# A change to a kernel

A Trainium2 kernel in Tile for eight cores. Each change is traced through the code before it is run; then its result is given, and at the end why.

## The inputs

From the reference program:

~~~python
D_MODEL = 1024
BATCH = 1
SEQ = 1024
DEPTH = 1
D_SSM = D_MODEL // 2
SSM_GROUP = 16
N_SSM_GROUPS = D_SSM // SSM_GROUP
SSM_STATE = 64
HEAD_DIM = 64
D_ATTN = D_MODEL - D_SSM
N_HEADS = D_ATTN // HEAD_DIM
N_KV_HEADS = 2
GQA = N_HEADS // N_KV_HEADS
D_KV = N_KV_HEADS * HEAD_DIM
D_IN = D_SSM + D_ATTN + 6 * D_KV + 3 * N_HEADS
CMP_BLOCK = 32
CMP_STRIDE = 16
SEL_BLOCK = 64
SEL_TOPK = 16
N_LOCAL_BLOCKS = 2
WINDOW = 512
Q_BLOCK = 128
N_BUCKETS = 32
MAX_DISTANCE = 128
N_GROUPS = 4
EXPERTS_PER_GROUP = 8
TOPK_EXPERT = 2
D_EXPERT = D_MODEL // 4
EPS = 1e-6
NEG = -1e30
BIG = 1e9
kernel_name = 'hymba_s5_nsa_hier_moe_block'
~~~

The reference program's inputs, by name, type and shape, before any split over the cores:

~~~text
x: bfloat16 [1, 1024, 1024]
norm1_g: bfloat16 [1, 1024]
norm2_g: bfloat16 [1, 1024]
final_g: bfloat16 [1024]
w_in: bfloat16 [1, 1024, 1816]
w_out: bfloat16 [1, 1024, 1024]
ssm_a_re: bfloat16 [1, 32, 64]
ssm_a_im: bfloat16 [1, 32, 64]
ssm_b_re: bfloat16 [1, 32, 64, 16]
ssm_b_im: bfloat16 [1, 32, 64, 16]
ssm_c_re: bfloat16 [1, 32, 16, 64]
ssm_c_im: bfloat16 [1, 32, 16, 64]
ssm_d: bfloat16 [1, 32, 16]
ssm_log_dt: bfloat16 [1, 32]
ssm_w_glu: bfloat16 [1, 512, 1024]
cmp_pos: bfloat16 [1, 2, 32, 64]
cmp_w1: bfloat16 [1, 2, 32, 64, 64]
cmp_w2: bfloat16 [1, 2, 64, 64]
rel_bias: bfloat16 [32, 8]
router_g_w: bfloat16 [1, 1024, 4]
router_g_b: bfloat16 [1, 4]
router_e_w: bfloat16 [1, 4, 1024, 8]
router_e_b: bfloat16 [1, 4, 8]
exp_w_gate: bfloat16 [1, 4, 8, 1024, 256]
exp_w_up: bfloat16 [1, 4, 8, 1024, 256]
exp_w_down: bfloat16 [1, 4, 8, 256, 1024]
~~~

## The kernel

This version passes the check below. Parts that the changes do not touch are left out, as marked.

~~~python
import itertools
import math
import numpy as np
import ml_dtypes
import concourse.bass as bass
import concourse.tile as tile
from concourse import mybir
F32 = mybir.dt.float32
BF = mybir.dt.bfloat16
FP16 = mybir.dt.float16
I32 = mybir.dt.int32
U32 = mybir.dt.uint32
ALU = mybir.AluOpType
ACT = mybir.ActivationFunctionType
AX = mybir.AxisListType
FILL = (0, 0, 1, 1, 0, 0, 1, 1, 1, 1, 1, 1, 1, 1, 1, 1, 0)
GROUPS = [list(range(8))]
CORES = ("core_a", "core_b", "hbm")
NEG = 1.0e30
CAP = 48
SHARE = {name: names[0] for names in (
    ("w_in", "eg"), ("skv", "ed"), ("wout", "every"), ("w1", "oneh"), ("sq", "sq2", "sq3"),
    ("xg", "x2"), ("sF", "x2g"), ("sqq", "h2_hl"), ("rqq", "x1"), ("qT", "h2_T"),
    ("sph", "sys", "y1_hl", "eyo0"), ("srn", "sg_x", "y1_T", "eyo1"), ("sE", "yg_hl", "exg0"), ("sft", "yg_T", "exg1"),
    ("sT", "yat_hl", "exg2"), ("sET", "cmo", "yat_T", "exg3"), ("sug", "sgl", "yk0"), ("sU", "hb", "yk1"), ("sW", "sg_y", "ra", "fin"),
    ("sR", "cT"), ("sX", "ce"),
    ("xh", "zt"), ("kvT0", "eyo2"), ("kvT1", "eyo3"), ("su", "y1"), ("xl", "g2"), ("u", "gf"),
) for name in names}
GC = math.sqrt(2.0 / math.pi)
def input_shard_spec():
    return {
        "x": (None, CORES, None),
        "ssm_a_re": (None, CORES, None),
        "ssm_a_im": (None, CORES, None),
        "ssm_b_re": (None, CORES, None, None),
        "ssm_b_im": (None, CORES, None, None),
        "ssm_c_re": (None, CORES, None, None),
        "ssm_c_im": (None, CORES, None, None),
        "ssm_d": (None, CORES, None),
        "ssm_log_dt": (None, CORES),
        "rel_bias": (None, CORES),
        "exp_w_gate": (None, ("core_a", "core_b"), "hbm", None, None),
        "exp_w_up": (None, ("core_a", "core_b"), "hbm", None, None),
        "exp_w_down": (None, ("core_a", "core_b"), "hbm", None, None),
    }
def _bucket(n):
    n = np.maximum(n, 0)
    nf = np.maximum(n, 1).astype(np.float32)
    large = 16 + (np.log(nf / 16) / math.log(8.0) * 16).astype(np.int32)
    return np.where(n < 16, n, np.minimum(large, 31))
def _constants():
    c = {}
    b16 = ml_dtypes.bfloat16
    eye = np.eye(128, dtype=np.float32)
    c["eye_b"] = eye.astype(b16)
    c["eye_h"] = eye.astype(np.float16)
    c["eye_f"] = np.concatenate([eye, np.zeros((128, 128), np.float32)], 1)
    c["shift_b"] = np.concatenate([eye, np.zeros((128, 128), np.float32)], 1).astype(b16)
    c["rev_b"] = eye[::-1].copy().astype(b16)
    rev119 = np.zeros((128, 128), np.float32)
    rev119[:119, :119] = np.eye(119)[::-1]
    c["rev119_b"] = rev119.astype(b16)
    k = np.arange(128)
    c["tri_b"] = (k[:, None] < k[None, :]).astype(b16)
    c["wmask_b"] = np.where(k[None, :] <= k[:, None], NEG, 0.0).astype(b16)
    d = np.arange(128)
    oh = np.zeros((32, 128), np.float32)
    oh[_bucket(d), d] += 1.0
    oh[31, :] -= 1.0
    c["oh_b"] = np.concatenate([-oh, -oh[:, ::-1]], 1).astype(b16)
    base = np.where(np.arange(2048) < 1023, NEG, 0.0).astype(np.float32)
    base = np.concatenate([base, np.where(np.arange(512) >= 256, NEG, 0.0).astype(np.float32)])
    c["base_f"] = base[None, :]
    jj = np.concatenate([np.arange(7, -1, -1), np.arange(1, 9)]).astype(np.float32)
    row = np.concatenate([jj, np.arange(128), np.arange(128)]).astype(np.float32)
    c["ramp_f"] = np.broadcast_to(row[None], (128, row.size)).copy()
    sel = np.zeros((16, 128), np.float32)
    sel[np.arange(16), 112 + np.arange(16)] = 1.0
    c["seld_f"] = np.concatenate([sel, np.eye(16, dtype=np.float32)], 1)
    small = np.zeros((128, 128), np.float32)
    small[:, 0:32] = np.arange(32)[None]
    e = np.arange(32)
    small[:, 32:64] = ((e % 4 // 2 * 8 + e // 4) * CAP)[None]
    small[:, 74] = 0.0
    small[:, 75] = 4096.0
    small[:, 64:72] = np.arange(8)[None]
    small[:, 72] = (np.arange(128) >= 31)
    small[:, 73] = np.arange(128)
    c["small_f"] = small
    vals = np.zeros((128, 2, 8, 4, 2), np.float32)
    vals[:, 0, :, :, 0] = np.arange(128)[:, None, None]
    vals[:, 1, :, :, 0] = (np.arange(8) * 128)[None, :, None]
    vals[:, 1, :, :, 1] = (np.arange(8) * CAP)[None, :, None] - 4096
    c["vals_b"] = vals.reshape(128, 128).astype(b16)
    c["iota_b"] = np.broadcast_to(np.arange(128)[None], (128, 128)).astype(b16).copy()
    return c
def _pack(names, c, dtype):
    where, parts, at = {}, [], 0
    for n in names:
        a = c[n]
        full = np.zeros((128, a.shape[1]), a.dtype)
        full[:a.shape[0]] = a
        where[n] = (at, at + a.shape[1])
        at += a.shape[1]
        parts.append(full)
    return np.concatenate(parts, 1).astype(dtype), where
def kernel(tc, ins, outs):
    _Kernel(tc, ins, outs).run()
class _Kernel:
    dbg = None
    def __init__(self, tc, ins, outs):
        self.tc, self.nc, self.ins, self.outs = tc, tc.nc, ins, outs
    def t(self, name, shape, dt=F32, **kw):
        if name in SHARE:
            kw["tag"] = SHARE[name]
        return self.sb.tile(shape, dt, name=name, **kw)
    def dump(self, name, ap):
        if self.dbg is not None:
            self.dbg(self.nc, name, ap)
    def tt(self, eng, out, a, b, op):
        return eng.tensor_tensor(out=out, in0=a, in1=b, op=op)
    def stt(self, out, a, s, b, op0, op1, **kw):
        return self.nc.vector.scalar_tensor_tensor(out=out, in0=a, scalar=s, in1=b, op0=op0, op1=op1, **kw)
    def a2a(self, out_ap, in_ap, shared, **kw):
        tc = self.tc
        with tc.collective(replica_groups=GROUPS, shared_outs=[shared], sems=1) as cc:
            inc = cc.remote_dma_broadcast_einops(out_ap, in_ap, remote_sem=cc.sems[0], **kw)
            cc.wait_inc(cc.sems[0], inc, acquire=[shared])
    def rsqrt_mean(self, out, ssq):
        nc = self.nc
        v = self.t(f"rs{self.uid()}", [128, 1])
        nc.vector.tensor_scalar(out=v[:], in0=ssq, scalar1=1.0 / 1024, scalar2=1e-6, op0=ALU.mult, op1=ALU.add)
        nc.gpsimd.tensor_tensor(out=out, in0=v[:], in1=self.mhalf[:], op=ALU.pow)
    _n = 0
    def uid(self):
        _Kernel._n += 1
        return _Kernel._n
    def run(self):
        tc = self.tc
        with tc.sbuf_pool(name="sb", bufs=1) as sb, tc.psum_pool(name="ps", bufs=1) as ps:
            self.sb, self.ps = sb, ps
            self.load()
            with tc.manual_schedule(engines={mybir.EngineType.PE}):
                self.project_in()
                self.tables()
                self.project()
                side = itertools.chain(self.ssm_prep(), self.ssm(), self.compress(), self.compressed(), self.glu())
                next(side)
                next(side)
                self.turn(side)
                self.attention(side)
                self.mix()
                self.route()
                self.experts()
                self.finish()
    def ps_s(self, shape=(128, 1024), dt=F32):
        return self.ps.tile(list(shape), dt, name="pss", tag="s", bufs=2)
    def ps_t(self, shape=(128, 8, 128), dt=BF):
        return self.ps.tile(list(shape), dt, name="pst", tag="tp", bufs=2)
    def ps_m(self, shape=(128, 512), dt=F32):
        return self.ps.tile(list(shape), dt, name="psm", tag="m", bufs=1)
    _x = 0
    def ps_x(self, shape=(128, 512), dt=F32):
        self._x += 1
        return (self.ps_m, self.ps_o)[self._x % 2](shape, dt)
    def ps_o(self, shape=(128, 512), dt=F32):
        return self.ps.tile(list(shape), dt, name="pso", tag="o", bufs=1)
    def load(self):
        nc, ins = self.nc, self.ins
        sy, gp = nc.sync, nc.gpsimd
        self.x = self.t("x", [128, 1024], BF)
        sy.dma_start(out=self.x[:], in_=ins["x"][0])
        consts = _constants()
        self.base = consts["base_f"]
        b16 = ml_dtypes.bfloat16
        self.c = {}
        def pack(name, names, np_dt, dt, eng):
            arr, where = _pack(names, consts, np_dt)
            d = nc.inline_tensor(arr, name="cst_" + name)
            tl = self.t("c_" + name, list(arr.shape), dt)
            eng.dma_start(out=tl[:], in_=d[:, :])
            for n, (lo, hi) in where.items():
                self.c[n] = tl[:, lo:hi]
        pack("b0", ("shift_b", "oh_b"), b16, BF, sy)
        self.c["eye_b"] = self.c["shift_b"][:, 0:128]
        g1 = self.t("g1", [128, 8], BF)
        sy.dma_start(out=g1[:], in_=ins["norm1_g"][0].rearrange("(k p) -> p k", p=128))
        self.g1 = g1
        ac = nc.scalar
        self.are = self.t("are", [128, 2], BF)
        self.aim = self.t("aim", [128, 2], BF)
        self.ldt = self.t("ldt", [128, 2], BF)
        for b in range(2):
            ac.dma_start(out=self.ldt[b * 64:(b + 1) * 64, :],
                         in_=ins["ssm_log_dt"][0].rearrange("(a b) -> b a", b=2)[b:b + 1, :].to_broadcast([64, 2]))
        for tl, n in ((self.are, "ssm_a_re"), (self.aim, "ssm_a_im")):
            ac.dma_start(out=tl[:], in_=ins[n][0].rearrange("(a b) p -> (b p) a", b=2))
        pack("f0", ("ramp_f", "seld_f"), np.float32, F32, sy)
        w = self.t("w_in", [128, 8, 1816], BF)
        wsrc = ins["w_in"][0].rearrange("(k p) c -> p k c", p=128)
        sy.dma_start(out=w[:, :, 1024:1536], in_=wsrc[:, :, 1024:1536])
        self.sb_b = self.t("sb_b", [128, 2, 2, 16], BF)
        for i, n in enumerate(("ssm_b_re", "ssm_b_im")):
            sy.dma_start(out=self.sb_b[:, :, i, :], in_=ins[n][0].rearrange("(a b) p h -> (b p) a h", b=2))
        self.sb_c = self.t("sb_c", [16, 2, 4, 64], BF)
        for i, n in enumerate(("ssm_c_re", "ssm_c_im")):
            sy.dma_start(out=self.sb_c[:, i], in_=ins[n][0].rearrange("g h p -> h g p"))
        self.dd = self.t("dd", [16, 4], BF)
# ... lines 209 to 214 left out
        td = nc.dram_tensor("t_dram", [2560], F32)
# ... lines 216 to 236 left out
    def behind(self, inst, first):
        self.tc.add_manual_dep(getattr(inst, "ins", inst), getattr(first, "ins", first).name,
                               mybir.DependencyInfo(mybir.DependencyClass.Sync, mybir.DependencyReason.DATA), reason="late load")
        return inst
    def load_w1(self, first):
        self.w1 = self.t("w1", [128, 32, 2, 64], BF)
        for r in range(2):
            for i in range(2):
                self.behind(self.nc.sync.dma_start(out=self.w1[r * 64:(r + 1) * 64, :, i],
                                                   in_=self.ins["cmp_w1"][0, i].rearrange("l d e -> d l e")), first)
    def load_late(self, first):
        nc, ins = self.nc, self.ins
        sy = nc.sync
        chain = [first, first]
        def ld(out, in_):
            chain.append(self.behind(sy.dma_start(out=out, in_=in_), chain[-2]))
# ... lines 253 to 283 left out
        self.ybuf = [nc.dram_tensor(f"yb_dram{h}", [8 * CAP, 1024], BF) for h in range(2)]
# ... lines 285 to 295 left out
    def project_in(self):
        nc, tc = self.nc, self.tc
        V, S, G, PE = nc.vector, nc.scalar, nc.gpsimd, nc.tensor
# ... lines 299 to 311 left out
        S.copy(out=xh[:], in_=xg[:])
# ... lines 313 to 319 left out
    def project(self):
        nc, tc = self.nc, self.tc
        V, S, G, PE = nc.vector, nc.scalar, nc.gpsimd, nc.tensor
        rstd, xh, xl = self.pj
        def mm(out, lo, n):
            for k in range(8):
                PE.matmul(out, xh[:, k, :], self.w_in[:, k, lo:lo + n], start=k == 0, stop=False)
            for k in range(8):
                PE.matmul(out, xl[:, k, :], self.w_in[:, k, lo:lo + n], start=False, stop=k == 7)
# ... lines 329 to 331 left out
        def spread(z, t0, t1):
            zz = z[:, 0:(t1 - t0) * 128].rearrange("p (t k d) -> p k t d", k=2, d=64)
            for k in range(2):
                S.activation(skv[:, k, 0, t0:t1, 0, :], zz[:, k], ACT.Copy, scale=rstd[:])
                self.stt(skv[:, k, 0, t0:t1, 1, :], zz[:, k], rstd[:], skv[:, k, 0, t0:t1, 0, :], ALU.mult, ALU.subtract)
            n = (t1 - t0) * 128
            src = [skv[:, k, 0, t0:t1].rearrange("p t l d -> p (t l d)").unsqueeze(1) for k in range(2)]
            dst = [skv[:, k, 1:4, t0:t1].rearrange("p j t l d -> p j (t l d)") for k in range(2)]
            V.tensor_copy(out=dst[0], in_=src[0].to_broadcast([128, 3, n]))
            S.copy(out=dst[1][:, 0:1], in_=src[1])
            V.tensor_copy(out=dst[1][:, 1:2], in_=src[1])
            G.tensor_copy(out=dst[1][:, 2:3], in_=src[1])
# ... lines 344 to 361 left out
        S.copy(out=qv[:, :, 3, :], in_=qv[:, :, 2, :])
# ... lines 363 to 370 left out
        ud = nc.dram_tensor("u_dram", [1024, 64], F32)
        pat = "R p S f -> S p R f"
        with tc.collective(replica_groups=GROUPS, shared_outs=[self.rkv[:], self.rqg[:], ud[:, :]], sems=3) as cc:
            n0 = cc.remote_dma_broadcast_einops(self.rkv[:].rearrange("p r t l d -> p r (t l d)"), skv[:].rearrange("p k j t l d -> p (k j) (t l d)"),
                                                remote_sem=cc.sems[0], rearrange=pat)
            n1 = cc.remote_dma_broadcast_einops(self.rqg[:], sq_[:], remote_sem=cc.sems[1], rearrange=pat)
            n2 = cc.remote_dma_broadcast_einops(ud[:, :].rearrange("(r p) f -> r p f", p=128), su[:], remote_sem=cc.sems[2], rearrange="R p S f -> S R p f")
            cc.wait_inc(cc.sems[0], n0, acquire=[self.rkv[:]])
            cc.wait_inc(cc.sems[1], n1, acquire=[self.rqg[:]])
            cc.wait_inc(cc.sems[2], n2, acquire=[ud[:, :]])
        self.rq = self.rqg[:, :, 0:256].rearrange("p r (a d) -> p r a d", a=4)
        self.tt(V, self.rg[:], self.rqg[:, :, 256:260], self.rqg[:, :, 260:264], ALU.add)
# ... lines 383 to 388 left out
    def ssm_prep(self):
        nc = self.nc
        V, S, G, PE = nc.vector, nc.scalar, nc.gpsimd, nc.tensor
# ... lines 392 to 407 left out
        MAGIC = 12582912.0
# ... lines 409 to 416 left out
        L = self.t("sL", [128, 2, 2, 16])
        self.tt(V, L[:], tr[:, :, :, 0:16], mag[:].unsqueeze(2).to_broadcast([128, 2, 2, 16]), mul)
        LI, LR = L[:, :, 0], L[:, :, 1]
# ... lines 420 to 449 left out
        E = self.t("sE", [128, 2, 2, 8, 16])
# ... lines 451 to 468 left out
        C = self.t("sC", [128, 2, 2, 16])
        V.tensor_copy(out=C[:], in_=cps[:])
        CN = self.t("sCN", [128, 2, 16])
        V.tensor_scalar(out=CN[:], in0=C[:, 1], scalar1=-1.0, scalar2=None, op0=mul)
        F = self.t("sF", [128, 2, 2, 2, 8, 16])
        G.memset(F[:], 0.0)
        ft = self.t("sft", [128, 2, 2, 8, 16])
        for a in range(2):
# ... lines 477 to 479 left out
            cn = CN[:, a].unsqueeze(1).to_broadcast(sh)
            for i, (p, r, op) in enumerate(((cr, cn, add), (cn, cr, sub))):
                self.tt(V, ft[:, a, 0], lr, p, mul)
                self.tt(V, ft[:, a, 1], li, r, mul)
# ... lines 484 to 486 left out
        CZ = self.t("sCZ", [128, 2, 2, 2, 16], BF)
# ... lines 488 to 495 left out
        EH = self.t("sEH", [128, 2, 2, 2, 128], BF)
# ... lines 497 to 506 left out
        K = self.t("sK", [128, 3, 64], BF)
# ... lines 508 to 518 left out
        T = self.t("sT", [128, 4, 8, 16])
# ... lines 520 to 525 left out
        ET = self.t("sET", [128, 2, 2, 128])
        V.tensor_copy(out=ET[:], in_=ep[:])
        self.s_state = (tr, mag, F, T, ET)
    def ssm(self):
        nc = self.nc
        V, S, G, PE = nc.vector, nc.scalar, nc.gpsimd, nc.tensor
# ... lines 532 to 539 left out
        U = self.t("sU", [128, 4, 128])
# ... lines 541 to 549 left out
        W = self.t("sW", [128, 2, 2, 128])
        X = self.t("sX", [128, 2, 2, 129])
# ... lines 552 to 559 left out
        R = self.t("sR", [128, 2, 2, 128])
# ... lines 561 to 582 left out
        yd = nc.dram_tensor("y_dram", [128, 512], F32)
        self.a2a(yd[:, :].rearrange("(c t) (r f) -> c t r f", t=8, r=8), ys[:].rearrange("p t g h -> p t (g h)"), yd[:, :],
                 rearrange="R (S c) t f -> S c t R f")
        self.y1 = self.t("y1", [128, 512])
        nc.gpsimd.dma_start(out=self.y1[:], in_=yd[:, :])
    def gelu(self, out, in_, shape, nm):
        S = self.nc.scalar
        a = self.t(nm + "_x", shape)
        b = self.t(nm + "_y", shape)
        S.activation(a[:], in_, ACT.Copy, scale=0.5)
        self.stt(b[:], in_, 0.08943, a[:], ALU.mult, ALU.mult)
        self.stt(b[:], b[:], 1.0, in_, ALU.add, ALU.mult)
        S.activation(b[:], b[:], ACT.Tanh, scale=GC)
        self.stt(out, b[:], 1.0, a[:], ALU.add, ALU.mult)
    def tables(self):
        nc = self.nc
        V, PE = nc.vector, nc.tensor
# ... lines 600 to 604 left out
        td = self.td
        nc.sync.dma_start(out=td[1023:1151].unsqueeze(0), in_=row[:, 0:128])
        nc.sync.dma_start(out=td[2176:2304].unsqueeze(0), in_=row[:, 128:256])
        near = self.t("near", [128, 256])
        far = self.t("farc", [119, 128])
        nc.sync.dma_start(out=near[:], in_=bass.AP(td, 2048, [[1, 128], [1, 256]]))
        nc.sync.dma_start(out=far[:], in_=bass.AP(td, 0, [[16, 119], [1, 128]]))
        self.near = self.t("nearb", [128, 2, 256], BF)
        self.cbias = self.t("cbias", [119, 2, 128], BF)
# ... lines 614 to 616 left out
    def tr8(self, dst, src, eng):
        p = self.ps_t()
        for r in range(8):
            self.nc.tensor.transpose(p[:, r, :], src(r), self.c["eye_b"][:])
        if eng is self.nc.scalar:
            eng.copy(out=dst, in_=p[:].rearrange("p r c -> p (r c)"))
        else:
            eng.tensor_copy(out=dst, in_=p[:].rearrange("p r c -> p (r c)"))
    def turn(self, side):
        nc = self.nc
        V, S = nc.vector, nc.scalar
        self.kvT = [self.t(f"kvT{i}", [128, 1024], BF) for i in range(4)]
        self.ksT, self.kwT = self.kvT[2], self.kvT[3]
        self.qT = self.t("qT", [128, 2, 1024], BF)
        for n, (i, tns) in enumerate(((2, 2), (3, 4))):
            self.tr8(self.kvT[i][:], lambda r: self.rkv[:, r, tns].rearrange("p l d -> p (l d)"), (V, S)[n % 2])
        next(side)
        for i in range(2):
            self.tr8(self.qT[:, i], lambda r: self.rq[:, r, 2 * i:2 * i + 2].rearrange("p l d -> p (l d)"), (V, S)[i])
        next(side)
    def compress(self):
        nc = self.nc
        V, S, G, PE = nc.vector, nc.scalar, nc.gpsimd, nc.tensor
# ... lines 640 to 675 left out
    def scores(self, s, b0, b1, q, keys, more):
        PE = self.nc.tensor
        qs = slice(q * 128, q * 128 + 128)
        PE.matmul(s[:, b0 * 128:b1 * 128], self.qT[:, 0, qs], keys, start=True, stop=False)
        for lo, hi, l, r in more:
            PE.matmul(s[:, lo * 128:hi * 128], l, r, start=False, stop=False)
        PE.matmul(s[:, b0 * 128:b1 * 128], self.qT[:, 1, qs], keys, start=False, stop=True)
    def attention(self, between):
        nc = self.nc
        V, S, G, PE = nc.vector, nc.scalar, nc.gpsimd, nc.tensor
# ... lines 686 to 695 left out
        def first(i):
# ... lines 697 to 711 left out
            m = self.sb.tile([128, 1], F32, name="am", tag="am", bufs=4)
            V.tensor_reduce(out=m[:], in_=s[:, 0:n], axis=AX.X, op=ALU.min)
            pr = self.sb.tile([128, 1024], FP16, name="apr", tag="apr", bufs=3)
            S.activation(pr[:, 0:n], s[:, 0:n], ACT.Exp, bias=m[:], scale=-1.0, accum_out=den[:, q, 1 + br:2 + br])
            st[i] = (pr, k0, nb)
        def second(i):
            pr, k0, nb = st[i]
            pt = self.ps_t(dt=FP16)
            for b in range(nb):
                PE.transpose(pt[:, b, :], pr[:, b * 128:(b + 1) * 128], c["eye_h"][:])
            pT = self.sb.tile([128, 8, 128], FP16, name="apT", tag="apT", bufs=2)
            S.copy(out=pT[:, 0:nb], in_=pt[:, 0:nb])
            st[i] = (pT, k0, nb)
        def third(i):
# ... lines 726 to 735 left out
            w = self.sb.tile([128, 2], F32, name="aw", tag="aw", bufs=3)
# ... lines 737 to 756 left out
    def compressed(self):
        nc = self.nc
        V, S, G, PE = nc.vector, nc.scalar, nc.gpsimd, nc.tensor
# ... lines 760 to 795 left out
    def split_T(self, src, n, nm, strided=False):
        nc = self.nc
        V, S = nc.vector, nc.scalar
        hl = self.t(nm + "_hl", [128, 2, n * 128], BF)
        S.copy(out=hl[:, 0], in_=src)
        self.tt(V, hl[:, 1], src, hl[:, 0], ALU.subtract)
        T = self.t(nm + "_T", [128, 2, n, 128], BF)
# ... lines 803 to 812 left out
    def glu(self):
        nc = self.nc
        V, S, G, PE = nc.vector, nc.scalar, nc.gpsimd, nc.tensor
# ... lines 816 to 829 left out
    def mix(self):
        nc = self.nc
        V, S, G, PE = nc.vector, nc.scalar, nc.gpsimd, nc.tensor
        ygT = self.ygT
        ra = self.t("ra", [128, 8, 64])
        self.a2a(ra[:], self.ya[:], ra[:], rearrange="R p S f -> S p R f")
        acc = [self.ps_m(), self.ps_o()]
        for i, T in enumerate((ygT, None)):
            if i == 1:
                T, _ = self.split_T(ra[:].rearrange("p r f -> p (r f)"), 4, "yat")
# ... lines 840 to 849 left out
        self.hT = self.t("h2_T", [128, 2, 8, 128], BF)
        for n in range(2):
            w = slice(n * 512, n * 512 + 512)
            self.tt(V, self.x1[:, w], acc[n][:], self.x[:, w], ALU.add)
            S.copy(out=hl[:, 0, w], in_=self.x1[:, w])
            self.tt(G, self.hb[:, w], self.x1[:, w], self.g2[:, w], ALU.mult)
            self.tt(V, hl[:, 1, w], self.x1[:, w], hl[:, 0, w], ALU.subtract)
            S.activation(sq[:, w], self.x1[:, w], ACT.Square, accum_out=ssq[:, n:n + 1])
            p = self.ps_t()
            for h in range(2):
                for k in range(4):
                    PE.transpose(p[:, 4 * h + k, :], hl[:, h, n * 512 + k:n * 512 + 512:4], self.c["eye_b"][:])
            for h, eng in ((0, S.copy), (1, V.tensor_copy)):
                eng(out=self.hT[:, h, 4 * n:4 * n + 4], in_=p[:, 4 * h:4 * h + 4])
        self.tt(V, ssq[:, 0:1], ssq[:, 0:1], ssq[:, 1:2], ALU.add)
        self.r2 = self.t("rstd2", [128, 1])
        self.rsqrt_mean(self.r2[:], ssq[:, 0:1])
        self.dump("x1", self.x1[:])
    def route(self):
        nc = self.nc
        V, S, G, PE = nc.vector, nc.scalar, nc.gpsimd, nc.tensor
        c = self.c
        sm = c["small_f"]
        r2 = self.r2
        lp = self.ps_m((128, 40))
        steps = [(h, w, k) for k in range(8) for h, w in ((0, 0), (0, 1), (1, 0))]
        for i, (h, w, k) in enumerate(steps):
            PE.matmul(lp[:], self.hT[:, h, k], self.rw[:, w, k], start=i == 0, stop=i == len(steps) - 1)
        lg = self.t("lg", [128, 40])
        self.stt(lg[:], lp[:], r2[:], self.rb[:], ALU.mult, ALU.add)
        gm = self.t("gm", [128, 8])
        gi = self.t("gi", [128, 8], U32)
        V.max(out=gm[:], in_=lg[:, 0:8])
        V.max_index(out=gi[:], in_max=gm[:], in_values=lg[:, 0:8])
        gid = self.t("gid", [128, 1])
        V.tensor_copy(out=gid[:], in_=gi[:, 0:1])
        pen = self.t("pen", [128, 4])
        V.tensor_scalar(out=pen[:], in0=sm[:, 64:68], scalar1=gid[:], scalar2=-1.0, op0=ALU.is_equal, op1=ALU.add)
        le = self.t("le", [128, 32])
        self.stt(le[:].rearrange("p (o e) -> p o e", o=4), pen[:].unsqueeze(2).to_broadcast([128, 4, 8]), NEG,
                 lg[:, 8:40].rearrange("p (o e) -> p o e", o=4), ALU.mult, ALU.add)
        em = self.t("em", [128, 8])
        ei = self.t("ei", [128, 8], U32)
        V.max(out=em[:], in_=le[:])
        V.max_index(out=ei[:], in_max=em[:], in_values=le[:])
        e2 = self.t("e2", [128, 2])
        V.tensor_copy(out=e2[:], in_=ei[:, 0:2])
        M = self.t("mk", [128, 2, 32], BF)
        for k in range(2):
            V.tensor_scalar(out=M[:, k], in0=sm[:, 0:32], scalar1=e2[:, k:k + 1], scalar2=None, op0=ALU.is_equal)
        pay = self.t("pay", [128, 66], BF)
        self.tt(V, pay[:, 0:32], M[:, 0], M[:, 1], ALU.add)
        rp = self.ps_o((128, 32))
        PE.matmul(rp[:], c["tri_b"][:], pay[:, 0:32], start=True, stop=False)
        PE.matmul(rp[:, 1:32:2], self.ones_b[:], pay[:, 0:32:2], start=False, stop=True)
        V.tensor_copy(out=pay[:, 64:65], in_=r2[:])
        self.tt(V, pay[:, 65:66], r2[:], pay[:, 64:65], ALU.subtract)
        V.tensor_copy(out=pay[:, 32:64], in_=rp[:])
        self.hall = nc.dram_tensor("h_all", [1024, 1024], BF)
        self.pall = self.t("pall", [128, 8, 66], BF)
        with self.tc.collective(replica_groups=GROUPS, shared_outs=[self.hall[:, :], self.pall[:]], sems=2) as cc:
            n0 = cc.remote_dma_broadcast_einops(self.hall[:, :].rearrange("(r p) d -> r p d", p=128), self.hb[:], remote_sem=cc.sems[0], repeat="R p d -> S R p d")
            n1 = cc.remote_dma_broadcast_einops(self.pall[:], pay[:], remote_sem=cc.sems[1], repeat="R p f -> S p R f")
            cc.wait_inc(cc.sems[0], n0, acquire=[self.hall[:, :]])
            cc.wait_inc(cc.sems[1], n1, acquire=[self.pall[:]])
        gx = self.t("gx", [128, 4])
        gd = self.t("gd", [128, 1])
        ngm = self.t("ngm", [128, 1])
        V.tensor_scalar(out=ngm[:], in0=gm[:, 0:1], scalar1=-1.0, scalar2=None, op0=ALU.mult)
        S.activation(gx[:], lg[:, 0:4], ACT.Exp, bias=ngm[:], accum_out=gd[:])
        dl = self.t("dl", [128, 1])
        self.tt(V, dl[:], em[:, 1:2], em[:, 0:1], ALU.subtract)
        S.activation(dl[:], dl[:], ACT.Exp)
        wk = self.t("wk", [128, 2])
        t1 = self.t("wt1", [128, 1])
        V.tensor_scalar(out=t1[:], in0=dl[:], scalar1=1.0, scalar2=gd[:], op0=ALU.add, op1=ALU.mult)
        V.reciprocal(out=wk[:, 0:1], in_=t1[:])
        self.tt(V, wk[:, 1:2], wk[:, 0:1], dl[:], ALU.mult)
        self.wk = wk
        rr = self.t("rr", [128, 2, 32])
        self.tt(V, rr[:, 0], rp[:], sm[:, 32:64], ALU.add)
        self.tt(V, rr[:, 1], rr[:, 0], M[:, 1], ALU.mult)
        self.tt(V, rr[:, 0], rr[:, 0], M[:, 0], ALU.mult)
        rs = self.t("rsum", [128, 2])
        V.tensor_reduce(out=rs[:], in_=rr[:], axis=AX.X, op=ALU.add)
        self.ret = self.t("ret", [128, 2], I32)
        V.tensor_copy(out=self.ret[:], in_=rs[:])
        self.dump("wk", wk[:]); self.dump("e2", e2[:]); self.dump("pay", pay[:])
    def experts(self):
        nc = self.nc
        V, S, G, PE = nc.vector, nc.scalar, nc.gpsimd, nc.tensor
        c = self.c
        pid = V.partition_id()
        me = self.t("me", [128, 2, 8, 4], BF)
        for a in range(2):
            V.tensor_copy(out=me[:, a], in_=self.pall[:, :, bass.ds(pid * 4 + 32 * a, 4)])
        mf = me[:, 0].rearrange("p r i -> p (r i)")
        sp = self.ps_m((128, 32))
        PE.matmul(sp[:], c["tri_b"][:], mf, start=True, stop=False)
        for r in range(1, 8):
            PE.matmul(sp[:, 4 * r:32], self.ones_b[:], mf[:, 0:32 - 4 * r], start=False, stop=r == 7)
        slot = self.t("slot", [128, 32])
        self.stt(slot[:], sp[:], 1.0, mf, ALU.add, ALU.mult)
        V.tensor_scalar(out=slot[:], in0=slot[:], scalar1=-1.0, scalar2=None, op0=ALU.add)
        vv = c["vals_b"].rearrange("p (a r i v) -> p a r i v", a=2, r=8, i=4)
        V.tensor_copy(out=vv[:, 0, :, :, 1], in_=me[:, 1])
        oh = self.t("oneh", [128, 4, 8, 128], BF)
        gx = self.t("gix", [128, 4, 2], U32)
        off = c["small_f"][:, 74:76]
        xgs = []
        for i in range(4):
            for r in range(8):
                V.tensor_scalar(out=oh[:, i, r], in0=c["iota_b"][:], scalar1=slot[:, r * 4 + i:r * 4 + i + 1], scalar2=None, op0=ALU.is_equal)
            ip = self.ps_t((128, 2), F32)
            for r in range(8):
                for a in range(2):
                    PE.matmul(ip[:], oh[:, i, r], vv[:, a, r, i], start=r == 0 and a == 0, stop=r == 7 and a == 1)
            self.tt(V, gx[:, i], ip[:], off, ALU.add)
            xg = self.t(f"exg{i}", [128, 1024], BF)
            G.indirect_dma_start(out=xg[:], out_offset=None, in_=self.hall[:, :],
                                 in_offset=bass.IndirectOffsetOnAxis(ap=gx[:, i, 0:1], axis=0))
            xgs.append(xg)
        rq = self.ps_m((128, 4, 2))
        for i in range(4):
            for r in range(8):
                PE.matmul(rq[:, i], oh[:, i, r], self.pall[:, r, 64:66], start=r == 0, stop=r == 7)
        rn = self.t("ern", [128, 3, 4])
        V.tensor_reduce(out=rn[:, 0], in_=rq[:], axis=AX.X, op=ALU.add)
        V.tensor_scalar(out=rn[:, 1], in0=rn[:, 0], scalar1=0.5, scalar2=None, op0=ALU.mult)
        self.tt(V, rn[:, 2], rn[:, 0], rn[:, 1], ALU.mult)
        rbuf = nc.dram_tensor("rb_dram", [16 * CAP, 1024], BF)
        hds = [None] * 4
        def up(i):
            xt = self.ps_t()
            for k in range(8):
                PE.transpose(xt[:, k, :], xgs[i][:, k * 128:(k + 1) * 128], c["eye_b"][:])
            xT = self.sb.tile([128, 8, 128], BF, name="exT", tag="exT", bufs=2)
            V.tensor_copy(out=xT[:, 0:4], in_=xt[:, 0:4])
            S.copy(out=xT[:, 4:8], in_=xt[:, 4:8])
            hp = self.ps_s((128, 512))
            for k in range(8):
                PE.matmul(hp[:], xT[:, k], self.eg[:, i, k], start=k == 0, stop=k == 7)
            sg = self.sb.tile([128, 256], F32, name="esg", tag="esg", bufs=2)
            S.activation(sg[:], hp[:, 0:256], ACT.Tanh, scale=rn[:, 1, i:i + 1])
            self.stt(sg[:], sg[:], 1.0, hp[:, 0:256], ALU.add, ALU.mult)
            hds[i] = self.sb.tile([128, 256], BF, name="ehd", tag="ehd", bufs=2)
            self.stt(hds[i][:], sg[:], rn[:, 2, i:i + 1], hp[:, 256:512], ALU.mult, ALU.mult)
        def down(i):
            ht = self.ps_t((128, 2, 128))
            for k in range(2):
                PE.transpose(ht[:, k, :], hds[i][:, k * 128:(k + 1) * 128], c["eye_b"][:])
            hT = self.sb.tile([128, 2, 128], BF, name="ehT", tag="ehT", bufs=2)
            V.tensor_copy(out=hT[:], in_=ht[:])
            yo = self.t(f"eyo{i}", [128, 1024], BF)
            for n in range(2):
                yp = (self.ps_m, self.ps_o)[n]()
                w = slice(n * 512, n * 512 + 512)
                for k in range(2):
                    PE.matmul(yp[:], hT[:, k], self.ed[:, i, k, w], start=k == 0, stop=k == 1)
                (V.tensor_copy, S.copy)[n](out=yo[:, w], in_=yp[:])
            ybuf = self.ybuf[i // 2]
            G.indirect_dma_start(out=ybuf[:, :], out_offset=bass.IndirectOffsetOnAxis(ap=gx[:, i, 1:2], axis=0),
                                 in_=yo[:], in_offset=None, bounds_check=8 * CAP - 1, oob_is_err=False)
            if i % 2:
                h = i // 2 * 8 * CAP
                part = rbuf[h:h + 8 * CAP, :]
                self.a2a(part.rearrange("(r c) d -> r c d", r=8), ybuf[:, :].rearrange("(s c) d -> s c d", s=8), part,
                         rearrange="R S c d -> S R c d")
        up(0)
        for i in range(4):
            if i < 3:
                up(i + 1)
            down(i)
        self.yk = []
        for k in range(2):
            y = self.t(f"yk{k}", [128, 1024], BF)
            G.indirect_dma_start(out=y[:], out_offset=None, in_=rbuf[:, :],
                                 in_offset=bass.IndirectOffsetOnAxis(ap=self.ret[:, k:k + 1], axis=0))
            self.yk.append(y)
    def finish(self):
        nc = self.nc
        V, S, G = nc.vector, nc.scalar, nc.gpsimd
        x2 = self.t("x2", [128, 1024])
        xg = self.t("x2g", [128, 1024])
        sq = self.t("sq3", [128, 1024], BF)
        ssq = self.t("ssq3", [128, 2])
        fin = self.t("fin", [128, 1024], BF)
        r = self.t("rstd3", [128, 1])
        halves = [slice(n * 512, n * 512 + 512) for n in range(2)]
        for n, w in enumerate(halves):
            self.stt(x2[:, w], self.yk[0][:, w], self.wk[:, 0:1], self.x1[:, w], ALU.mult, ALU.add)
        for n, w in enumerate(halves):
            self.stt(x2[:, w], self.yk[1][:, w], self.wk[:, 1:2], x2[:, w], ALU.mult, ALU.add)
            S.activation(sq[:, w], x2[:, w], ACT.Square, accum_out=ssq[:, n:n + 1])
            self.tt((G, V)[n], xg[:, w], x2[:, w], self.gf[:, w], ALU.mult)
        self.tt(V, ssq[:, 0:1], ssq[:, 0:1], ssq[:, 1:2], ALU.add)
        self.rsqrt_mean(r[:], ssq[:, 0:1])
        V.tensor_scalar(out=fin[:, halves[1]], in0=xg[:, halves[1]], scalar1=r[:], scalar2=None, op0=ALU.mult)
        S.activation(fin[:, halves[0]], xg[:, halves[0]], ACT.Copy, scale=r[:])
        every = self.t("every", [128, 8, 1024], BF)
        self.a2a(every[:], fin[:], every[:], repeat="R p f -> S p R f")
        nc.sync.dma_start(out=self.outs[0][0].rearrange("(r p) d -> p r d", p=128), in_=every[:])
~~~

## The check

Each version is built for the chip and then run in the instruction-level simulator with its race detector on. The run must end, and the outputs must be finite and agree with the reference within bounds. A version can fail by a data race, a semaphore race, a deadlock, NaN or inf, wrong values, a read of memory that it has not written, or a refusal by the build. The simulator fills memory that was never written with NaN and refuses most reads of bytes that still belong to an earlier tile. Tile gives a tile its slot at its first write; tiles of one tag take their slots in the order in which the code first writes them, while other ready work may be reordered; a deadlock over slots is found when the kernel is built.

## Change 1, to the kernel above

~~~diff
--- before.py
+++ after.py
@@ -5,6 +5,7 @@
 import concourse.bass as bass
 import concourse.tile as tile
 from concourse import mybir
+from concourse.replica_groups import get_cc_xor_peer_info
 F32 = mybir.dt.float32
 BF = mybir.dt.bfloat16
 FP16 = mybir.dt.float16
@@ -1047,5 +1048,16 @@
         V.tensor_scalar(out=fin[:, halves[1]], in0=xg[:, halves[1]], scalar1=r[:], scalar2=None, op0=ALU.mult)
         S.activation(fin[:, halves[0]], xg[:, halves[0]], ACT.Copy, scale=r[:])
         every = self.t("every", [128, 8, 1024], BF)
-        self.a2a(every[:], fin[:], every[:], repeat="R p f -> S p R f")
-        nc.sync.dma_start(out=self.outs[0][0].rearrange("(r p) d -> p r d", p=128), in_=every[:])
+        with self.tc.collective(replica_groups=GROUPS, shared_outs=[every[:]], sems=2) as cc:
+            for arm in self.tc.SwitchCoreId([mybir.EngineType.Pool], n=128):
+                rank = arm.logical % 8
+                for n, w in enumerate(halves):
+                    to = get_cc_xor_peer_info(arm.logical, rank)
+                    cc.remote_dma(every[:, rank, w], fin[:, w], remote_sem=cc.sems[n], pid=to.peer_pid,
+                                  routing_id=to.peer_routing_id, dma_engine_mask=to.peer_dma_mask)
+                if rank == 0:
+                    for n, w in enumerate(halves):
+                        inc = sum(bin(get_cc_xor_peer_info(arm.logical + r, r).peer_dma_mask).count("1") for r in range(8))
+                        cc.wait_inc(cc.sems[n], inc, acquire=[every[:, :, w]])
+        for w in halves:
+            nc.sync.dma_start(out=self.outs[0][0].rearrange("(r p) d -> p r d", p=128)[:, :, w], in_=every[:, :, w])
~~~

### Trace

1. Hunks in order.
 - Import hunk: adds the name `get_cc_xor_peer_info`. No buffer is touched.
 - `finish`, removed: `self.a2a(every[:], fin[:], every[:], repeat="R p f -> S p R f")`, with its one semaphore, its wait and its acquire of `every`.
 - `finish`, added collective: two semaphores, a `SwitchCoreId` over `mybir.EngineType.Pool` with n=128, and in each arm two `cc.remote_dma` calls writing `every[:, rank, w]` from `fin[:, w]`.
 - `finish`, added waits: `cc.wait_inc(cc.sems[n], inc, acquire=[every[:, :, w]])`, only under `if rank == 0:`.
 - `finish`, replaced store: one sync DMA becomes two, one per half. Each reads `every[:, :, w]` and writes columns w of the output.
 Tags and shapes do not change. `every` stays [128, 8, 1024] BF in the tag of `wout`, and `fin` stays in the tag of `sW`.

2. New names. `get_cc_xor_peer_info` comes from the import, `halves` is defined earlier in `finish`, and `GROUPS` is module level. `self.tc.SwitchCoreId` and `cc.remote_dma` are first used here, and the Trainium skill does not say what their builder checks. Nothing printed makes them illegal. The operands are SBUF to SBUF, both BF, 128 partitions from dim 0, and 512 contiguous elements per row (1024 bytes). The partition step is one row on both sides.

3. Space. No tile is added or enlarged. `every` takes 8 × 1024 × 2 = 16384 bytes per partition, as before. Two semaphores replace one in this collective, a small growth.

4. Who sends to whom? The second argument of the peer call is `rank = arm.logical % 8`. By its name, the call gives the peer at the exclusive-or of the core's number and that argument.
 - Logical 0, rank 0: 0 xor 0 = 0, so the core sends to itself, slot 0.
 - Logical 1, rank 1: 1 xor 1 = 0, slot 1.
 - Logical 5, rank 5: 5 xor 5 = 0, slot 5.
 - Logical 7, rank 7: 7 xor 7 = 0, slot 7.
 - Logical 13, rank 5 on a second chip: 13 xor 5 = 8, the first core of that chip.
 Every core therefore sends its two halves to one place, the rank-0 core of its group. The loop over n does not change the peer: the two trips use the same `to` and differ only in w and the semaphore. The removed broadcast carried `S` in its output, so it delivered to all eight receivers. The new code is a gather.

5. Does the wait count fit? On rank 0, `inc` sums the mask bits of `get_cc_xor_peer_info(arm.logical + r, r)` for r = 0..7. With logical 0 these are the sender and argument pairs (0,0), (1,1), ..., (7,7), exactly those of step 4. Each sender contributes one DMA per semaphore. If each participating engine posts one increment, the sum of bit counts is the full total of the eight DMAs. The Trainium skill says that several DMAs sharing a semaphore make intermediate values meaningless, because early completions of one may fill another's count. Here the wait is for the total of all eight, and no later DMA uses that semaphore, so only complete arrival meets it. Half 0 uses `sems[0]` and half 1 `sems[1]`, so the halves cannot fill each other. The count holds on rank 0.

6. Could ranks 1 to 7 hang? Their arms hold no `cc.wait_inc`, and no peer increments their two semaphores. Rank 0 receives from every sender without needing an answer beyond the collective's own readiness exchange. No cycle is visible in the printed lines.

7. Is `fin` ready before the sends? Its writes are the VectorE `tensor_scalar` for `halves[1]` and the ScalarE `activation` for `halves[0]`. `fin[:, w]` is the traced source operand in each arm, so the ordering from both writers into the Switch is derived from those accesses. No manual engine schedule other than PE is in force. That suspicion closes on the dependency tracked through `fin`.

8. Rank 0's final store. Each DMA reads `every[:, :, w]`, which the wait for its n acquired. For n = 0 the bytes are eight runs of columns 0..511, and for n = 1 columns 512..1023. The destination view "(r p) d -> p r d" is sliced identically, so rows r × 128 + p receive slot r. The two writes are disjoint and cover all 1024 × 1024 elements. Rank 0 gives the right output.

9. Ranks 1 to 7: who writes their `every` before the store? The store loop `for w in halves: nc.sync.dma_start(... in_=every[:, :, w])` stands outside both `if rank == 0` and the Switch, so each core executes it. On core 3 the candidate writers are:
 - its own `cc.remote_dma(every[:, 3, w], ...)`, whose destination is core 0's `every`, as 3 xor 3 = 0;
 - other cores' remote DMAs, all of which go to core 0;
 - any local write of `every`, of which there is none in `finish`.
 So not even core 3's own slot 3 is filled locally. All 16384 bytes per partition of `every` on that core receive no write under this name. The removed broadcast had filled them, and its `wait_inc` had covered the read on every core.

10. What do those bytes hold? By `SHARE`, `("wout", "every")` gives both tiles one tag in a pool with bufs=1. The earlier owner `wout` is loaded in an omitted region, so its exact extent is not seen. Where it was written, the bytes still belong to the earlier tile. Where it was not, they are the simulator's fill. Either way the first store DMA on cores 1 to 7 reads bytes that the current tile has not received. The Tile-level access record may consider `every` written, so the build can well accept the program. The execution is where it shows.

11. Could this read be harmless? Only if the check ignored cores 1 to 7 and the simulator let the read go. The code's `if rank == 0` shows a design in which only rank 0's result counts. However, the store of the unfilled buffer is not conditioned on rank, and the stated check refuses most stale or unwritten reads. If the read were let through, the outputs of seven cores would be old weights or NaN.

12. Is there a race on that buffer on ranks 1 to 7? No remote write arrives there, so nothing competes with the store's read. On rank 0 the acquire orders them. A data race is not the first symptom.

13. Weighing. Counting, peers, operands and space hold for rank 0. The fault is that the broadcast became a gather while all eight cores still read the whole of `every`. It is met on every schedule, at the first final store of a nonzero rank. The expected first symptom is a refused read of bytes still holding another tile's data or never written. NaN or wrong values rank behind it, if the read is tolerated. What remains uncertain is whether other cores' outputs and reads are examined.

Verdict before the run: it reads memory that it has not written, or goes out of bounds (chance of passing: 27 in 100).

### Result

The version read memory that it had not written, or went out of bounds.

~~~text
concourse.bass_interp.WorkerFailure: Worker process crashed during simulation: 2 (exit code 1), 3 (exit code 1), 4 (exit code 1), 5 (exit code 1), 6 (exit code 1), 7 (exit code 1), 8 (exit code 1)
Worker 2 raised RuntimeError: Attempt to read data for sbuf tensor every_1943 (id: 250) accessed memory that's potentially conflicting with
- wout_318 (line 117, id: 52)
(The other workers' errors are in this exception's `raised`, and on stderr.)
~~~

## Trying a fix

Step 9 found it: in the message `every_1943` is the `every` that the final stores read, and `wout_318` owned its bytes before. Workers 2 to 8 fit ranks 1 to 7, which receive nothing. Each rank must send both halves to all eight cores and acquire its own `every`.

~~~diff
--- before.py
+++ after.py
@@ -1052,12 +1052,11 @@
             for arm in self.tc.SwitchCoreId([mybir.EngineType.Pool], n=128):
                 rank = arm.logical % 8
-                for n, w in enumerate(halves):
-                    to = get_cc_xor_peer_info(arm.logical, rank)
+                for (n, w), r in itertools.product(enumerate(halves), range(8)):
+                    to = get_cc_xor_peer_info(arm.logical, r)
                     cc.remote_dma(every[:, rank, w], fin[:, w], remote_sem=cc.sems[n], pid=to.peer_pid,
                                   routing_id=to.peer_routing_id, dma_engine_mask=to.peer_dma_mask)
-                if rank == 0:
-                    for n, w in enumerate(halves):
-                        inc = sum(bin(get_cc_xor_peer_info(arm.logical + r, r).peer_dma_mask).count("1") for r in range(8))
-                        cc.wait_inc(cc.sems[n], inc, acquire=[every[:, :, w]])
+                for n, w in enumerate(halves):
+                    inc = sum(bin(get_cc_xor_peer_info(arm.logical ^ r, r).peer_dma_mask).count("1") for r in range(8))
+                    cc.wait_inc(cc.sems[n], inc, acquire=[every[:, :, w]])
         for w in halves:
             nc.sync.dma_start(out=self.outs[0][0].rearrange("(r p) d -> p r d", p=128)[:, :, w], in_=every[:, :, w])
~~~

For r = 0..7 the exclusive-or reaches each core of the group once, so every `every` receives eight slots per half. A receiver's senders are `arm.logical ^ r` with argument r, which the count sums. Each store then follows its own acquire on every core. No space is added. The risks are the sixteen sends per arm in 128 arms and builder rules for `cc.remote_dma`; they leave a moderate doubt. Chance of passing: 77 in 100.

The patched version passed the check.

The run confirms that filling `every` on each rank ends the refused read, and that the sixteen sends per arm build and run; it was not run on a chip. The patch cures the fault. It keeps the two semaphores and the store per half, and gives up the delivery to rank 0 alone. "Each rank must send both halves to all eight cores" holds only because the final stores stand on all eight.

## Why change 1 failed

The rule that decides the case comes from the check above: most reads of bytes that still belong to an earlier tile are refused, this store's read among them. Before the change, `repeat="R p f -> S p R f"` filled every receiver, and each core waited before its store. With the change, the join pads the semaphore counts on ranks 1 to 7 up to rank 0's totals, so nothing holds their stores back either.

On a chip the same code would send leftover `wout` bytes to the outputs of seven cores (not run).

The trace in hindsight. The forecast was right, and by the right cause. Step 9 decided it, and step 10 named the earlier owner, which the message confirms.

Step 13's "NaN or wrong values rank behind it" is untested, because the read was refused.

Steps 4 and 5 rested on the helper's name and on one increment per engine in the mask, a guess. The patched version uses the helper with all eight arguments and the same bit count, and its pass supports both readings. Step 10 left the extent of `wout` to omitted lines. The result settles step 11's doubt in part: reads on the other cores are checked. Whether their outputs are compared is not shown, since the patched version fills them all.

To carry over. When a broadcast into a buffer becomes sends to one core, check that every core that later reads the buffer still has the bytes it reads written, by a send to it or by a write of its own. Otherwise it reads an earlier tile's bytes or memory never written.
